# A change to a kernel

A Trainium2 kernel in Tile for eight cores. Each change is traced through the code before it is run; then its result is given, and at the end why.

## The inputs

From the reference program:

~~~python
D_MODEL = 1024
BATCH = 1
SEQ = 512
DEPTH = 2
CHUNK = 64
N_META = 16
N_HEADS_A = 8
HEAD_DIM = 64
D_A = N_HEADS_A * HEAD_DIM
N_IDX_HEADS = 8
IDX_DIM = HEAD_DIM
TOPK_MAX = 256
POOL_WINDOWS = (2, 4, 8, 16)
N_POOL_GROUPS = len(POOL_WINDOWS)
D_B = D_MODEL // 2
POOL_GROUP_DIM = D_B // N_POOL_GROUPS
Q_BLOCK = 128
ROPE_THETA = 10000.0
EPS = 1e-6
NEG_INF = -1e30
IN_WIDTHS = (D_A, HEAD_DIM, HEAD_DIM, D_A, D_B, D_B, N_IDX_HEADS * IDX_DIM, IDX_DIM, N_IDX_HEADS, 2 * D_MODEL)
D_IN = sum(IN_WIDTHS)
kernel_name = 'hybrid_dsa_pool_gated_block'
_drawn_inputs = setup_float32
def setup_float32(seed: int = 0) -> dict:
    key = jax.random.key(0)
    ks = jax.random.split(key, 12)
    def nrm(k, shape, scale):
        return scale * jax.random.normal(k, shape, jnp.float32)
    return {
        'x': nrm(ks[0], (BATCH, SEQ, D_MODEL), 1.0),
        'meta_tokens': nrm(ks[1], (N_META, D_MODEL), 1.0),
        'norm_gain': 1.0 + nrm(ks[2], (DEPTH, D_MODEL), 0.05),
        'w_in': nrm(ks[3], (DEPTH, D_MODEL, D_IN), D_MODEL ** -0.5),
        'q_norm_gain': 1.0 + nrm(ks[4], (DEPTH, HEAD_DIM), 0.05),
        'k_norm_gain': 1.0 + nrm(ks[5], (DEPTH, HEAD_DIM), 0.05),
        'pool_w': nrm(ks[6], (DEPTH, N_POOL_GROUPS, POOL_GROUP_DIM, POOL_GROUP_DIM), POOL_GROUP_DIM ** -0.5),
        'pool_b': nrm(ks[7], (DEPTH, D_B), 0.02),
        'pool_scale': 1.0 + nrm(ks[8], (DEPTH, D_B), 0.1),
        'w_branch_a': nrm(ks[9], (DEPTH, D_A, D_MODEL), D_A ** -0.5),
        'w_branch_b': nrm(ks[10], (DEPTH, D_B, D_MODEL), D_B ** -0.5),
        'w_out': nrm(ks[11], (DEPTH, D_MODEL, D_MODEL), D_MODEL ** -0.5),
    }
def setup_float32(seed=0):
    import zlib
    import numpy as np
    out = dict(_drawn_inputs(seed))
    spreads = {}
    factors = {'q_norm_gain': 8.0, 'k_norm_gain': 8.0, 'pool_b': 6.016}
    for name, (base, spread) in spreads.items():
        noise = np.random.default_rng([zlib.crc32(name.encode()), seed]).standard_normal(out[name].shape)
        drawn = base * np.exp(spread * noise) if base else spread * noise
        out[name] = jnp.asarray(drawn.astype(out[name].dtype))
    for name, factor in factors.items():
        out[name] = (out[name] * factor).astype(out[name].dtype)
    return out
def setup_inputs():
    return {k: jnp.asarray(v).astype(jnp.bfloat16) for k, v in setup_float32(0).items()}
~~~

## The kernel

This version passes the check below.

~~~python
import ml_dtypes
import numpy as np
from concourse import mybir
import concourse.bass as bass
from concourse.dve_ops import TENSOR_TENSOR_REDUCE_ADD_MAX
BF = mybir.dt.bfloat16
F16 = mybir.dt.float16
F32 = mybir.dt.float32
F32R = mybir.dt.float32r
A = mybir.AluOpType
AF = mybir.ActivationFunctionType
GROUPS = [list(range(8))]
NT = 80
EPS = 1e-6
def input_shard_spec():
    return {"x": (None, ("core_a", "core_b", "hbm"), None)}
def _core_tables():
    inv = (1.0 / (np.float32(10000.0) ** (np.arange(0, 64, 2, dtype=np.float32) / np.float32(64)))).astype(np.float32)
    tab = np.zeros((8, 128, 160 + 264), np.float32)
    for c in range(8):
        pos = np.concatenate([16 + 64 * c + np.arange(64), np.arange(16)]).astype(np.float32)
        ang = (pos[:, None] * inv[None, :]).astype(np.float32)
        cos, sin = np.cos(ang).astype(np.float32).T, np.sin(ang).astype(np.float32).T
        tab[c, :, 0:80] = np.concatenate([cos, cos, cos, cos], 0)
        tab[c, :, 80:160] = np.concatenate([sin, sin, sin, sin], 0)
        for half in range(2):
            own = (64 * np.arange(8)[:, None] + 32 * half + np.arange(32)[None, :]).reshape(-1)
            idx = np.concatenate([16 + own, 8 * half + np.arange(8)])
            vis = np.concatenate([own // 64 <= c, np.ones(8, bool)])
            tab[c, 64 * half : 64 * half + 64, 160:] = np.where(vis, -(idx * 1e-30), -1e30)[None, :]
    return tab.reshape(8 * 128, 424)
def _common_tables():
    ident = np.eye(128, dtype=np.float32)
    q = np.arange(128) % 64
    pair = (q[:, None] == q[None, :]).astype(np.float32)
    rot = np.zeros((128, 128), np.float32)
    for b in (0, 64):
        for d in range(32):
            rot[b + d + 32, b + d] = -1.0
            rot[b + d, b + d + 32] = 1.0
    rotd = np.zeros((128, 128), np.float32)
    rotd[0:64, 0:64] = rotd[0:64, 64:128] = rot[0:64, 0:64]
    sel_a, sel_b = pair.copy(), pair.copy()
    sel_a[64:], sel_b[:64] = 0.0, 0.0
    return np.concatenate([ident, sel_a, sel_b, rot, rotd], 1).astype(ml_dtypes.bfloat16)
def _pool_table():
    inv = np.zeros((4, 16), np.float32)
    for g, w in enumerate((2, 4, 8, 16)):
        inv[g] = 1.0 / np.minimum(np.arange(1, 17), w)
    return np.broadcast_to(inv.reshape(1, 64), (128, 64)).astype(np.float32)
def kernel(tc, ins, outs):
    nc = tc.nc
    ctab = nc.inline_tensor(_core_tables(), name="core_tab")
    gtab = nc.inline_tensor(_common_tables(), name="common_tab")
    itab = nc.inline_tensor(_pool_table(), name="pool_tab")
    nc.scalar.preload_act_table_set("natural_log_exp_and_others")
    pid_sp = nc.sync.partition_id()
    pid_g = nc.gpsimd.partition_id()
    with (
        tc.sbuf_pool(name="const", bufs=1) as cst,
        tc.sbuf_pool(name="wts", bufs=1) as wp2,
        tc.sbuf_pool(name="wts1", bufs=1) as wp1,
        tc.sbuf_pool(name="work", bufs=1) as wk,
        tc.sbuf_pool(name="work2", bufs=2) as wk2,
        tc.psum_pool(name="pj", bufs=8) as ppj,
    ):
        w_in = ins["w_in"]
        xr = cst.tile([NT, 1024], BF, name="xr")
        nc.sync.dma_start(out=xr[0:64, :], in_=ins["x"][0])
        nc.sync.dma_start(out=xr[64:80, :], in_=ins["meta_tokens"][:, :])
        def wsrc(l, a, b):
            return w_in[l].rearrange("(k p) n -> p k n", p=128)[:, :, a:b]
        W = [dict(), dict()]
        def load_w(l, key, gate=None):
            d = W[l]
            def hold(t):
                if gate is not None:
                    nc.gpsimd.tensor_copy(t[0:1, 0, 0:1], gate[0:1, 1, 0:1])
            if key == "I":
                t = wp2.tile([128, 8, 584], BF, name="WI")
                hold(t)
                for hf in range(2):
                    nc.sync.dma_start(out=t[:, 4 * hf : 4 * hf + 4, :], in_=wsrc(l, 2176, 2760)[:, 4 * hf : 4 * hf + 4, :])
            elif key == "Q":
                t = wp2.tile([128, 8, 640], BF, name="WQ")
                hold(t)
                nc.sync.dma_start(out=t[:], in_=wsrc(l, 0, 640))
            elif key == "G":
                t = wp2.tile([128, 8, 512], BF, name="WG")
                hold(t)
                nc.sync.dma_start(out=t[:], in_=wsrc(l, 640, 1152))
            elif key == "U":
                t = wp2.tile([128, 8, 1024], BF, name="WU")
                hold(t)
                nc.sync.dma_start(out=t[:, :, 0:512], in_=wsrc(l, 1152, 1664))
                nc.sync.dma_start(out=t[:, :, 512:1024], in_=wsrc(l, 1664, 2176))
            elif key == "M":
                t = wp1.tile([128, 8, 2048], BF, name="WM")
                hold(t)
                for hf in (1, 0):
                    nc.sync.dma_start(out=t[:, :, 1024 * hf : 1024 * hf + 1024], in_=wsrc(l, 2760 + 1024 * hf, 3784 + 1024 * hf))
            elif key == "A":
                t = wp1.tile([128, 4, 1024], BF, name="WA")
                hold(t)
                nc.sync.dma_start(out=t[:], in_=ins["w_branch_a"][l].rearrange("(k p) n -> p k n", p=128))
            elif key == "B":
                t = wp1.tile([128, 4, 1024], BF, name="WB")
                hold(t)
                nc.sync.dma_start(out=t[:], in_=ins["w_branch_b"][l].rearrange("(k p) n -> p k n", p=128))
            elif key == "O":
                t = wp1.tile([128, 8, 1024], BF, name="WO")
                hold(t)
                nc.sync.dma_start(out=t[:], in_=ins["w_out"][l].rearrange("(k p) n -> p k n", p=128))
            d[key] = t
        gb = cst.tile([128, 640], BF, name="gb")
        nc.scalar.dma_start(out=gb[:], in_=gtab[:, :])
        sv = cst.tile([40, 128], BF, name="sv")
        nc.scalar.dma_start(out=sv[0:16, :], in_=ins["norm_gain"].rearrange("l (k p) -> (l k) p", p=128))
        nc.scalar.dma_start(out=sv[16:24, :], in_=ins["pool_b"].rearrange("l (k p) -> (l k) p", p=128))
        nc.scalar.dma_start(out=sv[24:32, :], in_=ins["pool_scale"].rearrange("l (k p) -> (l k) p", p=128))
        for i, nm in enumerate(("q_norm_gain", "k_norm_gain")):
            g = ins[nm]
            r = 32 + 4 * i
            for dup_ in range(2):
                o = 64 * dup_
                nc.gpsimd.dma_start(out=sv[r : r + 2, o : o + 64], in_=g[:, :])
                nc.gpsimd.dma_start(out=sv[r + 2 : r + 4, o : o + 32], in_=g[:, 32:64])
                nc.gpsimd.dma_start(out=sv[r + 2 : r + 4, o + 32 : o + 64], in_=g[:, 0:32])
        load_w(0, "I")
        ct = cst.tile([128, 424], F32, name="ct")
        nc.sync.dma_start(out=ct[:], in_=ctab[bass.ds(pid_sp * 128, 128), :])
        load_w(0, "Q")
        pw = cst.tile([128, 8, 128], BF, name="pw")
        invt = cst.tile([128, 64], F32, name="invt")
        gf = cst.tile([128, 640], F32, name="gf")
        nc.vector.tensor_copy(gf[:], gb[:])
        idb, sel = gb[:, 0:128], (gb[:, 128:256], gb[:, 256:384])
        ident = gf[:, 0:128]
        rot = gf[:, 384:512]
        rotd = gf[0:64, 512:640]
        dup = gf[0:64, 128:256]
        invc = invt[:].rearrange("p (g t) -> p g t", g=4)
        cosT, sinT, vmask = ct[:, 0:80], ct[:, 80:160], ct[:, 160:424]
        id16 = cst.tile([128, 128], F16, name="id16")
        nc.vector.tensor_copy(id16[:], idb)
        onesr = cst.tile([128, 128], F32R, name="onesr")
        nc.vector.memset(onesr[:].bitcast(F32), 1.0 / 1024.0)
        blkr = cst.tile([128, 128], F32R, name="blkr")
        nc.vector.memset(blkr[:].bitcast(F32), 0.0)
        nc.vector.memset(blkr[0:64, 0:64].bitcast(F32), 1.0 / 64.0)
        nc.vector.memset(blkr[64:128, 64:128].bitcast(F32), 1.0 / 64.0)
        ones1 = cst.tile([128, 1], F32, name="ones1")
        nc.vector.memset(ones1[:], 1.0)
        epsc = cst.tile([128, 1], F32, name="epsc")
        nc.vector.memset(epsc[:], EPS)
        QI = cst.tile([128, 8, 128], F32, name="QI")
        nc.gpsimd.memset(QI[:], 0.0)
        QB = cst.tile([128, 4, 160], F32, name="QB")
        nc.gpsimd.memset(QB[:], 0.0)
        U = cst.tile([128, 4, 112], F32, name="U")
        nc.gpsimd.memset(U[:], 0.0)
        ps = ppj.tile([128, 8, NT], BF, name="pj", tag="pj")
        for k in range(8):
            nc.tensor.transpose(ps[:, k, :], xr[:, k * 128 : (k + 1) * 128], idb[0:NT, 0:NT])
        xT = wk2.tile([128, 8, NT], F32, name="xT")
        nc.vector.tensor_copy(xT[:], ps[:])
        ps = ppj.tile([128, 40], BF, name="pj", tag="pj")
        nc.tensor.transpose(ps[:], sv[:], idb[0:40, 0:40])
        vec = cst.tile([128, 40], F32, name="vec")
        nc.vector.tensor_copy(vec[:], ps[:])
        hps = cst.tile([128, 8], F32, name="hps")
        nc.vector.tensor_scalar(out=hps[:], in0=vec[:, 24:32], scalar1=1.0, scalar2=None, op0=A.mult)
        for l in range(2):
            last = l == 1
            Wl = W[l]
            gain = vec[:, 8 * l : 8 * l + 8]
            def bc(ap, n):
                return ap.unsqueeze(1).broadcast_to([ap.shape[0], n, ap.shape[1]])
            sq = wk.tile([128, 8, NT], F32R, name="sq", tag="LS")
            nc.scalar.activation(out=sq[:], in_=xT[:], func=AF.Square)
            xg = wk.tile([128, 8, NT], F32, name="xg", tag="t25b")
            nc.vector.tensor_tensor(out=xg[:], in0=xT[:], in1=gain.unsqueeze(2).broadcast_to([128, 8, NT]), op=A.mult)
            ps = ppj.tile([128, NT], F32, name="pj", tag="pj")
            for k in range(8):
                nc.tensor.matmul(ps[:], lhsT=onesr[:], rhs=sq[:, k, :], start=k == 0, stop=k == 7)
            rstd = wk.tile([128, NT], F32, name="rstd")
            nc.scalar.activation(out=rstd[:], in_=ps[:], func=AF.Ln, bias=epsc[:])
            nc.scalar.activation(out=rstd[:], in_=rstd[:], func=AF.Exp, scale=-0.5)
            h32 = wk.tile([128, 8, NT], F32, name="h32", tag="t25a")
            hi = wk.tile([128, 8, NT], F16, name="hi")
            lo = wk.tile([128, 8, NT], F16, name="lo")
            for hf in range(2):
                s = slice(4 * hf, 4 * hf + 4)
                nc.vector.tensor_tensor(out=h32[:, s, :], in0=xg[:, s, :], in1=bc(rstd[:], 4), op=A.mult)
                nc.scalar.copy(out=hi[:, s, :], in_=h32[:, s, :])
                nc.vector.tensor_tensor(out=lo[:, s, :], in0=h32[:, s, :], in1=hi[:, s, :], op=A.subtract)
            def proj(out, lhs, n=NT, parts=(0, 1)):
                srcs = [(hi, lo)[i] for i in parts]
                tot = 8 * len(srcs)
                i = 0
                for src in srcs:
                    for k in range(8):
                        nc.tensor.matmul(out, lhsT=lhs(k), rhs=src[:, k, 0:n], start=i == 0, stop=i == tot - 1)
                        i += 1
            def cols(Wt, a, n):
                return lambda k: Wt[:, k, a : a + n]
            WI = Wl["I"]
            def kproj(Wt, a, name):
                ps0 = ppj.tile([64, NT], F32, name="pj", tag="pj")
                proj(ps0[:], cols(Wt, a, 64))
                raw = wk.tile([64, NT], F32, name="raw" + name)
                nc.scalar.copy(out=raw[:], in_=ps0[:])
                ps = ppj.tile([128, 2, NT], F32, name="pj", tag="pj")
                nc.tensor.matmul(ps[:, 0, :], lhsT=dup, rhs=raw[:], start=True, stop=True)
                nc.tensor.matmul(ps[:, 1, :], lhsT=rotd, rhs=raw[:], start=True, stop=True)
                return ps
            ps = kproj(WI, 512, "i")
            kr = wk.tile([128, 2, NT], F32, name="kr")
            nc.vector.tensor_tensor(out=kr[:, 0, :], in0=ps[:, 0, :], in1=cosT, op=A.mult)
            nc.vector.tensor_tensor(out=kr[:, 1, :], in0=ps[:, 1, :], in1=sinT, op=A.mult)
            kir = wk.tile([128, 40], F32, name="kir")
            for hf in range(2):
                r = slice(64 * hf, 64 * hf + 64)
                for o, n, b in ((0, 32, 32 * hf), (32, 8, 64 + 8 * hf)):
                    nc.vector.tensor_tensor(out=kir[r, o : o + n], in0=kr[r, 0, b : b + n], in1=kr[r, 1, b : b + n], op=A.add)
            KI = wk.tile([128, 8, 32], F32, name="KI")
            with tc.collective(replica_groups=GROUPS, shared_outs=[KI[:]], sems=1) as cc:
                (recv,) = cc.sems
                cc.remote_dma_broadcast_einops(KI[:], kir[:, 0:32], remote_sem=recv, repeat="R p f -> S p R f")
                cc.wait_inc(recv, 16, acquire=[KI[:]])
            if l == 0:
                load_w(0, "U", gate=KI)
            ps = ppj.tile([128, 2, 4, 64], F32, name="pj", tag="pj")
            qir = wk.tile([128, 4, 64], F32, name="qir")
            for p in range(4):
                proj(ps[:, 0, p, :], cols(WI, 128 * p, 128), n=64)
            nc.scalar.copy(out=qir[:], in_=ps[:, 0])
            nc.tensor.matmul(ps[:, 1].rearrange("p a b -> p (a b)"), lhsT=rot, rhs=qir[:].rearrange("p a b -> p (a b)"), start=True, stop=True)
            qt = wk.tile([128, 2, 4, 64], F32, name="qt", tag="q1")
            nc.vector.tensor_tensor(out=qt[:, 0], in0=qir[:], in1=bc(cosT[:, 0:64], 4), op=A.mult)
            nc.vector.tensor_tensor(out=qt[:, 1], in0=ps[:, 1], in1=bc(sinT[:, 0:64], 4), op=A.mult)
            for hf in range(2):
                r = slice(64 * hf, 64 * hf + 64)
                for par in range(2):
                    i = slice(64 * par, 64 * par + 64)
                    nc.vector.tensor_tensor(out=QI[r, par::2, r], in0=qt[i, 0], in1=qt[i, 1], op=A.add)
            ps0 = ppj.tile([64, 8], F32, name="pj", tag="pj")
            for i, src in enumerate((hi, lo)):
                for k in range(8):
                    nc.tensor.matmul(ps0[:], lhsT=src[:, k, 0:64], rhs=WI[:, k, 576:584], start=i == 0 and k == 0, stop=i == 1 and k == 7)
            wrow = wk.tile([64, 8], F32, name="wrow")
            nc.scalar.copy(out=wrow[:], in_=ps0[:])
            ps = ppj.tile([128, 8], F32, name="pj", tag="pj")
            nc.tensor.matmul(ps[:], lhsT=dup, rhs=wrow[:], start=True, stop=True)
            wcol = wk.tile([128, 8], F32, name="wcol")
            nc.scalar.copy(out=wcol[:], in_=ps[:])
            R = wk.tile([128, 8, 264], F32, name="R", tag="LS")
            spm = ppj.tile([128, 8, 8], F32, name="pj", tag="pj")
            for h in range(8):
                nc.tensor.matmul(spm[:, h, :], lhsT=QI[:, h, :], rhs=kir[:, 32:40], start=True, stop=True)
            nc.scalar.activation(out=R[:, :, 256:264], in_=spm[:], func=AF.Relu)
            S = wk2.tile([128, 264], F32, name="S")
            prev = vmask
            for p in range(4):
                sp = ppj.tile([128, 2, 256], F32, name="pj", tag="pj")
                for j in range(2):
                    nc.tensor.matmul(sp[:, j, :], lhsT=QI[:, 2 * p + j, :], rhs=KI[:].rearrange("p r f -> p (r f)"), start=True, stop=True)
                if p < 3:
                    nc.scalar.activation(out=R[:, 2 * p : 2 * p + 2, 0:256], in_=sp[:], func=AF.Relu)
                else:
                    for j in range(2):
                        nc.scalar.activation(out=R[:, 6 + j, 0:256], in_=sp[:, j, :], func=AF.Relu)
                for j in range(2):
                    h = 2 * p + j
                    S = wk2.tile([128, 264], F32, name="S")
                    nc.vector.scalar_tensor_tensor(out=S[:], in0=R[:, h, :], scalar=wcol[:, h : h + 1], in1=prev, op0=A.mult, op1=A.add)
                    prev = S[:]
            NR = 11
            LN = 8 * NR
            LO = 128 - LN
            sw = wk.tile([128, 264], F32, name="sw")
            m8 = wk.tile([128, LN], F32, name="m8")
            src = S
            for r in range(NR):
                m = m8[:, 8 * r : 8 * r + 8]
                nc.vector.max(out=m, in_=src[:])
                if r < NR - 1:
                    nc.vector.match_replace(out=sw[:], in_to_replace=m, in_values=src[:], imm_value=-3e38)
                    src = sw
            m8x = wk.tile([128, LN], F32, name="m8x")
            nc.vector.tensor_copy(m8x[0:64, :], m8[64:128, :])
            nc.vector.tensor_copy(m8x[64:128, :], m8[0:64, :])
            mm = wk.tile([128, LN - LO + 1], F32, name="mm")
            thr = wk.tile([128, 4], F32, name="thr")
            nc.vector.tensor_tensor(out=mm[:], in0=m8[:, LO - 1 : LN], in1=m8x[:, LO - 1 : LN][:, ::-1], op=A.min)
            nc.vector.reduce_max(out=thr[:, 0:1], in_=mm[:], axis=mybir.AxisListType.X)
            nc.vector.tensor_tensor(out=thr[:, 1:2], in0=m8[:, LN - 1 : LN], in1=thr[:, 0:1], op=A.is_gt)
            pf = ppj.tile([1, 1], F32, name="pj", tag="pj")
            nc.tensor.matmul(pf[:], lhsT=thr[:, 1:2], rhs=ones1[:], start=True, stop=True)
            fl = wk.tile([1, 1], mybir.dt.int32, name="fl")
            nc.vector.tensor_copy(fl[:], pf[:])
            nfl = nc.vector.value_load(fl[0:1, 0:1])
            with tc.If(nfl > 0):
                g8 = wk.tile([128, 128], F32, name="g8")
                g8x = wk.tile([128, 128], F32, name="g8x")
                src = S
                for r in range(16):
                    m = g8[:, 8 * r : 8 * r + 8]
                    nc.vector.max(out=m, in_=src[:])
                    if r < 15:
                        nc.vector.match_replace(out=sw[:], in_to_replace=m, in_values=src[:], imm_value=-3e38)
                        src = sw
                nc.vector.tensor_copy(g8x[0:64, :], g8[64:128, :])
                nc.vector.tensor_copy(g8x[64:128, :], g8[0:64, :])
                nc.vector.tensor_tensor(out=sw[:, 0:127], in0=g8[:, 0:127], in1=g8x[:, 0:127][:, ::-1], op=A.min)
                nc.vector.tensor_tensor(out=sw[:, 127:128], in0=g8[:, 127:128], in1=g8x[:, 127:128], op=A.max)
                nc.vector.reduce_max(out=thr[:, 0:1], in_=sw[:, 0:128], axis=mybir.AxisListType.X)
            nc.vector.tensor_scalar(out=thr[:, 2:3], in0=thr[:, 0:1], scalar1=-1e29, scalar2=None, op0=A.max)
            m2 = wk.tile([128, 264], BF, name="m2")
            nc.vector.tensor_scalar(out=m2[:], in0=S[:], scalar1=thr[:, 2:3], scalar2=-1e30, op0=A.is_lt, op1=A.mult)
            WQ, WU = Wl["Q"], Wl["U"]
            send = wk.tile([128, 128], F32, name="send")
            send16 = send[:].bitcast(F16)
            k2 = wk.tile([128, 4, NT], F32, name="k2")
            ps = kproj(WQ, 512, "k")
            ksq = wk.tile([128, NT], F32R, name="ksq")
            nc.scalar.activation(out=ksq[:], in_=ps[:, 0, :], func=AF.Square)
            ps2 = ppj.tile([128, NT], F32, name="pj", tag="pj")
            nc.tensor.matmul(ps2[:], lhsT=blkr[:], rhs=ksq[:], start=True, stop=True)
            krs = wk.tile([128, NT], F32, name="krs")
            cs = wk.tile([128, 4, NT], F32, name="cs")
            for i in range(2):
                for j, tab in enumerate((cosT, sinT)):
                    col = 32 + 4 * i + 2 * j + l
                    nc.gpsimd.tensor_scalar(out=cs[:, 2 * i + j, :], in0=tab, scalar1=vec[:, col : col + 1], scalar2=None, op0=A.mult)
            nc.scalar.activation(out=krs[:], in_=ps2[:], func=AF.Ln, bias=epsc[:])
            nc.scalar.activation(out=krs[:], in_=krs[:], func=AF.Exp, scale=-0.5)
            nc.vector.tensor_tensor(out=k2[:, 0:2, :], in0=ps[:], in1=cs[:, 2:4, :], op=A.mult)
            nc.vector.tensor_tensor(out=k2[:, 2, :], in0=k2[:, 0, :], in1=k2[:, 1, :], op=A.add)
            nc.vector.tensor_tensor(out=k2[:, 3, :], in0=k2[:, 2, :], in1=krs[:], op=A.mult)
            nc.scalar.copy(out=send[:, 0:64], in_=k2[:, 3, 0:64])
            rest = (0,)
            ps = ppj.tile([64, NT], F32, name="pj", tag="pj")
            proj(ps[:], cols(WQ, 576, 64), parts=rest)
            vT = wk.tile([64, 16], F16, name="vT")
            nc.gpsimd.memset(send[64:128, 64:96], 0.0)
            nc.scalar.copy(out=send16[0:64, 128:192], in_=ps[:, 0:64])
            nc.scalar.copy(out=vT[:], in_=ps[:, 64:80])
            RV = wk.tile([128, 9, 128], F32, name="RV")
            RV16 = RV[:].bitcast(F16)
            ps = ppj.tile([128, 4, NT], F32, name="pj", tag="pj")
            for p in range(4):
                proj(ps[:, p, :], lambda k, p=p: WU[:, k, 128 * p : 128 * p + 128], parts=rest)
            nc.scalar.copy(out=U[:, :, 48:112], in_=ps[:, :, 0:64])
            nc.scalar.copy(out=U[:, :, 16:32], in_=ps[:, :, 64:80])
            nc.scalar.copy(out=send16[:, 192:256].rearrange("p (g t) -> p g t", g=4), in_=ps[:, :, 48:64])
            mu = wk.tile([128, 4, 16], F16, name="mu")
            with tc.collective(replica_groups=GROUPS, shared_outs=[RV[:, 1:9, :]], sems=1) as cc:
                (recv,) = cc.sems
                cc.remote_dma_broadcast_einops(RV[:, 1:9, :], send[:], remote_sem=recv, repeat="R p f -> S p R f")
                cc.wait_inc(recv, 16, acquire=[RV[:, 1:9, :]])
            nc.scalar.copy(out=RV16[:, 0, 192:256].rearrange("p (g t) -> p g t", g=4), in_=ps[:, :, 64:80])
            nc.gpsimd.tensor_copy(U[:, :, 32:48], RV16[:, bass.ds(pid_g, 1), 192:256].rearrange("p o (g t) -> p (o g) t", g=4))
            if l == 0:
                nc.sync.dma_start(out=pw[:], in_=ins["pool_w"].rearrange("l g c d -> c (l g) d"))
                nc.sync.dma_start(out=invt[:], in_=itab[:, :])
                load_w(0, "G", gate=RV)
                load_w(0, "B")
                load_w(0, "M")
                load_w(0, "A")
                load_w(0, "O")
                load_w(1, "I")
                load_w(1, "Q")
                load_w(1, "U")
                load_w(1, "G")
            psq = ppj.tile([128, 4, NT], F32, name="pj", tag="pj")
            for p in range(4):
                proj(psq[:, p, :], lambda k, p=p: WQ[:, k, 128 * p : 128 * p + 128])
            qsq = wk.tile([128, 4, NT], F32R, name="qsq")
            nc.scalar.activation(out=qsq[:], in_=psq[:], func=AF.Square)
            q1 = wk.tile([128, 3, 4, NT], F32, name="q1")
            nc.vector.tensor_tensor(out=q1[:, 0], in0=psq[:], in1=bc(cs[:, 0, :], 4), op=A.mult)
            qraw = wk.tile([128, 4, NT], F32, name="qraw")
            nc.scalar.copy(out=qraw[:], in_=psq[:])
            psr = ppj.tile([128, 4, NT], F32, name="pj", tag="pj")
            nc.tensor.matmul(psr[:].rearrange("p a b -> p (a b)"), lhsT=rot, rhs=qraw[:].rearrange("p a b -> p (a b)"), start=True, stop=True)
            nc.vector.tensor_tensor(out=q1[:, 1], in0=psr[:], in1=bc(cs[:, 1, :], 4), op=A.mult)
            ps2 = ppj.tile([128, 4, NT], F32, name="pj", tag="pj")
            nc.tensor.matmul(ps2[:].rearrange("p a b -> p (a b)"), lhsT=blkr[:], rhs=qsq[:].rearrange("p a b -> p (a b)"), start=True, stop=True)
            qrs = wk.tile([128, 4, NT], F32, name="qrs")
            nc.scalar.activation(out=qrs[:], in_=ps2[:], func=AF.Ln, bias=epsc[:])
            nc.scalar.activation(out=qrs[:], in_=qrs[:], func=AF.Exp, scale=-0.5)
            nc.gpsimd.tensor_tensor(out=q1[:, 2], in0=q1[:, 0], in1=q1[:, 1], op=A.add)
            for h in range(2):
                r = slice(64 * h, 64 * h + 64)
                nc.gpsimd.tensor_tensor(out=QB[r, :, 64 * h : 64 * h + 64], in0=q1[r, 2, :, 0:64], in1=qrs[r, :, 0:64], op=A.mult)
                if not last:
                    nc.gpsimd.tensor_tensor(out=QB[r, :, 128 + 16 * h : 144 + 16 * h], in0=q1[r, 2, :, 64:80], in1=qrs[r, :, 64:80], op=A.mult)
            psv = ppj.tile([128, 5, 64], F16, name="pj", tag="pj")
            V = wk.tile([128, 5, 64], F16, name="V")
            vs = wk.tile([64, 8, 64], F16, name="vs")
            nc.scalar.copy(out=vs[:], in_=RV16[0:64, 1:9, 128:192])
            for t in range(4):
                nc.tensor.transpose(psv[:, t, :], vs[:, 2 * t : 2 * t + 2, :].rearrange("p a b -> p (a b)"), id16[0:64, 0:64])
            nc.tensor.transpose(psv[0:16, 4, :], vT[0:64, :], id16[0:64, 0:64])
            nc.scalar.copy(out=V[:, 0:4, :], in_=psv[:, 0:4, :])
            nc.scalar.copy(out=V[0:16, 4, :], in_=psv[0:16, 4, :])
            LS = wk.tile([128, 4, 528], F32, name="LS")
            lpm = ppj.tile([128, 4, 16], F32, name="pj", tag="pj")
            for p in range(4):
                lp = ppj.tile([128, 512], F32, name="pj", tag="pj")
                qw = QB[:, p, 0:128]
                nc.tensor.matmul(lp[:], lhsT=qw, rhs=RV[:, 1:9, 0:64], start=True, stop=True)
                nc.tensor.matmul(lpm[:, p, :], lhsT=qw, rhs=k2[:, 3, 64:80], start=True, stop=True)
                nc.scalar.copy(out=LS[:, p, 0:512], in_=lp[:])
            nc.scalar.copy(out=LS[:, :, 512:528], in_=lpm[:])
            def sigmoid(out, src):
                nc.scalar.activation(out=out, in_=src, func=AF.Exp, scale=-1.0)
                nc.scalar.activation(out=out, in_=out, func=AF.Ln, bias=1.0)
                nc.scalar.activation(out=out, in_=out, func=AF.Exp, scale=-1.0)
            nt = 64 if last else NT
            def gate(key, off):
                ps = ppj.tile([128, 4, NT], F32, name="pj", tag="pj")
                for p in range(4):
                    proj(ps[:, p, 0:nt], lambda k: Wl[key][:, k, off + 128 * p : off + 128 * p + 128], n=nt, parts=rest)
                th = wk.tile([128, 4, NT], F32, name="th", tag="th")
                sigmoid(th[:, :, 0:nt], ps[:, :, 0:nt])
                sg = wk.tile([128, 4, NT], F32, name="sg" + key)
                nc.vector.tensor_tensor(out=sg[:, :, 0:nt], in0=ps[:, :, 0:nt], in1=th[:, :, 0:nt], op=A.mult)
                return sg
            sgb = gate("U", 512)
            sga = gate("G", 0)
            a1 = wk.tile([128, 4, 112], F32, name="a1")
            a2 = wk.tile([128, 3, 112], F32, name="a2")
            a3 = wk.tile([128, 2, 112], F32, name="a3")
            a4 = wk.tile([128, 1, 112], F32, name="a4")
            gp = nc.gpsimd
            gp.tensor_tensor(out=a1[:, :, 1:112], in0=U[:, :, 1:112], in1=U[:, :, 0:111], op=A.add)
            gp.tensor_tensor(out=a2[:, :, 3:112], in0=a1[:, 1:4, 3:112], in1=a1[:, 1:4, 1:110], op=A.add)
            gp.tensor_tensor(out=a3[:, :, 7:112], in0=a2[:, 1:3, 7:112], in1=a2[:, 1:3, 3:108], op=A.add)
            gp.tensor_tensor(out=a4[:, :, 15:112], in0=a3[:, 1:2, 15:112], in1=a3[:, 1:2, 7:104], op=A.add)
            pm = wk.tile([128, 4, NT], F32, name="pm")
            for g, t in enumerate((a1, a2, a3, a4)):
                gp.tensor_scalar(out=pm[:, g, 0:64], in0=t[:, 0, 48:112], scalar1=0.5 / (1 << g), scalar2=None, op0=A.mult)
                gp.tensor_tensor(out=pm[:, g, 64:80], in0=t[:, 0, 16:32], in1=invc[:, g, :], op=A.mult)
            pooled = wk.tile([128, 4, NT], F16, name="pooled")
            gp.tensor_tensor(out=pooled[:, :, 0:64], in0=pm[:, :, 0:64], in1=U[:, :, 48:112], op=A.subtract)
            gp.tensor_tensor(out=pooled[:, :, 64:80], in0=pm[:, :, 64:80], in1=U[:, :, 16:32], op=A.subtract)
            ps = ppj.tile([128, 4, NT], F32, name="pj", tag="pj")
            for g in range(4):
                nc.tensor.matmul(ps[:, g, :], lhsT=pw[:, 4 * l + g, :], rhs=pooled[:, g, :], start=True, stop=True)
            mx = wk.tile([128, 4, NT], F32, name="mx")
            for g in range(4):
                nc.vector.tensor_scalar(out=mx[:, g, :], in0=ps[:, g, :], scalar1=vec[:, 16 + 4 * l + g : 17 + 4 * l + g], scalar2=hps[:, 4 * l + g : 4 * l + g + 1], op0=A.add, op1=A.mult)
            zb = wk.tile([128, 4, NT], F16, name="zb")
            gp.tensor_tensor(out=zb[:, :, 0:nt], in0=mx[:, :, 0:nt], in1=sgb[:, :, 0:nt], op=A.mult)
            tg = wk.tile([128, 16, NT], F32, name="tg")
            def merge(fs):
                for f0 in fs:
                    ps = ppj.tile([128, 4, NT], F32, name="pj", tag="pj")
                    for j in range(4):
                        proj(ps[:, j, 0:nt], lambda k: Wl["M"][:, k, 128 * (f0 + j) : 128 * (f0 + j) + 128], n=nt, parts=rest)
                    sigmoid(tg[:, f0 : f0 + 4, 0:nt], ps[:, :, 0:nt])
            merge((8, 12, 0, 4))
            zb2 = wk.tile([128, 8, NT], F32, name="zb2", tag="t25b")
            for hf in range(2):
                ps = ppj.tile([128, 4, NT], F32, name="pj", tag="pj")
                for j in range(4):
                    f = 4 * hf + j
                    for k in range(4):
                        nc.tensor.matmul(ps[:, j, 0:nt], lhsT=Wl["B"][:, k, 128 * f : 128 * f + 128], rhs=zb[:, k, 0:nt], start=k == 0, stop=k == 3)
                nc.vector.tensor_tensor(out=zb2[:, 4 * hf : 4 * hf + 4, 0:nt], in0=ps[:, :, 0:nt], in1=tg[:, 8 + 4 * hf : 12 + 4 * hf, 0:nt], op=A.mult)
            if last:
                xrow = wk.tile([64, 1024], F32, name="xrow", tag="q1")
                for hf in range(2):
                    ps = ppj.tile([64, 4, 128], F32, name="pj", tag="pj")
                    for j in range(4):
                        nc.tensor.transpose(ps[:, j, :], xT[:, 4 * hf + j, 0:64], ident)
                    nc.scalar.copy(out=xrow[:, 512 * hf : 512 * hf + 512], in_=ps[:].rearrange("p a b -> p (a b)"))
            MF = ppj.tile([128, 512], F32, name="pj", tag="pj")
            mfm = ppj.tile([128, 16], F32, name="pj", tag="pj")
            for hf in range(2):
                nc.tensor.matmul(MF[:].rearrange("p (r h f) -> p r h f", r=8, h=2)[:, :, hf, :], lhsT=sel[hf], rhs=m2[:, 0:256].rearrange("p (r f) -> p r f", r=8), start=True, stop=True)
                nc.tensor.matmul(mfm[:, 8 * hf : 8 * hf + 8], lhsT=sel[hf], rhs=m2[:, 256:264], start=True, stop=True)
            madd = wk.tile([128, 528], F32, name="madd")
            nc.scalar.copy(out=madd[:, 0:512], in_=MF[:])
            nc.vector.tensor_copy(madd[:, 512:528], mfm[:])
            po = ppj.tile([128, 4, NT], F32, name="pj", tag="pj")
            mq = None
            if not last:
                pm_ = ppj.tile([128, 16], F32, name="pj", tag="pj")
                for p in range(4):
                    qw = QB[:, p, 128:160]
                    nc.tensor.matmul(pm_[32 * p : 32 * p + 32, :], lhsT=qw, rhs=k2[:, 3, 64:80], start=True, stop=True, tile_position=(0, 32 * p))
                st = wk.tile([128, 4], F32, name="mst")
                nc.vector.reduce_max(out=st[:, 0:1], in_=pm_[:], axis=mybir.AxisListType.X)
                nc.vector.tensor_scalar(out=st[:, 1:2], in0=st[:, 0:1], scalar1=-0.125, scalar2=None, op0=A.mult)
                Pm = wk.tile([128, 16], F16, name="Pm")
                nc.scalar.activation(out=Pm[:], in_=pm_[:], func=AF.Exp, scale=0.125, bias=st[:, 1:2], accum_out=st[:, 2:3])
                nc.vector.reciprocal(out=st[:, 3:4], in_=st[:, 2:3])
                dm = wk.tile([128, 128], F16, name="dm")
                nc.vector.tensor_scalar(out=dm[:], in0=id16[:], scalar1=st[:, 3:4], scalar2=None, op0=A.mult)
                pst = ppj.tile([16, 128], F32, name="pj", tag="pj")
                nc.tensor.matmul(pst[:], lhsT=Pm[:], rhs=dm[:], start=True, stop=True)
                PmT = wk.tile([16, 4, 2, 16], F16, name="PmT")
                nc.scalar.copy(out=PmT[:].rearrange("p a b c -> p (a b c)"), in_=pst[:])
                for h in range(2):
                    nc.tensor.matmul(po[64 * h : 64 * h + 64, :, 64:80], lhsT=V[0:16, 4, :], rhs=PmT[:, :, h, :], start=True, stop=True, skip_group_check=True)
            for p in range(4):
                st = wk2.tile([128, 4], F32, name="st")
                Lm = wk2.tile([128, 528], F32, name="Lm")
                nc.vector.custom_op(TENSOR_TENSOR_REDUCE_ADD_MAX, out=Lm[:], in0=LS[:, p, :], in1=madd[:], s0=-3e38, s1=1.0, accum_out=st[:, 0:1])
                nc.vector.tensor_scalar(out=st[:, 1:2], in0=st[:, 0:1], scalar1=-0.125, scalar2=None, op0=A.mult)
                P = wk2.tile([128, 528], F16, name="P")
                nc.scalar.activation(out=P[:], in_=Lm[:], func=AF.Exp, scale=0.125, bias=st[:, 1:2], accum_out=st[:, 2:3])
                nc.vector.reciprocal(out=st[:, 3:4], in_=st[:, 2:3])
                dg = wk2.tile([128, 128], F16, name="dg")
                nc.vector.tensor_scalar(out=dg[:], in0=id16[:], scalar1=st[:, 3:4], scalar2=None, op0=A.mult)
                pt = ppj.tile([128, 4, 128], F32, name="pj", tag="pj")
                ptm = ppj.tile([16, 128], F32, name="pj", tag="pj")
                for t in range(4):
                    nc.tensor.matmul(pt[:, t, :], lhsT=P[:, 128 * t : 128 * t + 128], rhs=dg[:], start=True, stop=True, skip_group_check=True)
                nc.tensor.matmul(ptm[:], lhsT=P[:, 512:528], rhs=dg[:], start=True, stop=True)
                PT = wk2.tile([128, 5, 2, 64], F16, name="PT")
                nc.vector.tensor_copy(PT[:, 0:4].rearrange("p a b c -> p a (b c)"), pt[:])
                nc.scalar.copy(out=PT[0:16, 4].rearrange("p b c -> p (b c)"), in_=ptm[:])
                for h in range(2):
                    o = po[64 * h : 64 * h + 64, p, 0:64]
                    for t in range(4):
                        nc.tensor.matmul(o, lhsT=V[:, t, :], rhs=PT[:, t, h, :], start=t == 0, stop=False, skip_group_check=True)
                    nc.tensor.matmul(o, lhsT=V[0:16, 4, :], rhs=PT[0:16, 4, h, :], start=False, stop=True, skip_group_check=True)
            za = wk.tile([128, 4, NT], F16, name="za")
            nc.vector.scalar_tensor_tensor(out=za[:, :, 0:nt], in0=sga[:, :, 0:nt], scalar=1.0, in1=po[:, :, 0:nt], op0=A.mult, op1=A.mult)
            z = wk.tile([128, 8, NT], F16, name="z")
            za2 = wk.tile([128, 8, NT], F32, name="za2", tag="t25a")
            for hf in range(2):
                ps = ppj.tile([128, 4, NT], F32, name="pj", tag="pj")
                for j in range(4):
                    f = 4 * hf + j
                    for k in range(4):
                        nc.tensor.matmul(ps[:, j, 0:nt], lhsT=Wl["A"][:, k, 128 * f : 128 * f + 128], rhs=za[:, k, 0:nt], start=k == 0, stop=k == 3)
                s = slice(4 * hf, 4 * hf + 4)
                nc.vector.tensor_tensor(out=za2[:, s, 0:nt], in0=ps[:, :, 0:nt], in1=tg[:, s, 0:nt], op=A.mult)
                nc.vector.tensor_tensor(out=z[:, s, 0:nt], in0=za2[:, s, 0:nt], in1=zb2[:, s, 0:nt], op=A.add)
            if not last:
                xn = wk2.tile([128, 8, NT], F32, name="xT")
                for hf in range(2):
                    ps = ppj.tile([128, 4, NT], F32, name="pj", tag="pj")
                    for j in range(4):
                        f = 4 * hf + j
                        for k in range(8):
                            nc.tensor.matmul(ps[:, j, :], lhsT=Wl["O"][:, k, 128 * f : 128 * f + 128], rhs=z[:, k, :], start=k == 0, stop=k == 7)
                    s = slice(4 * hf, 4 * hf + 4)
                    nc.vector.scalar_tensor_tensor(out=xn[:, s, :], in0=ps[:], scalar=1.0, in1=xT[:, s, :], op0=A.mult, op1=A.add)
                xT = xn
                for key in ("M", "A", "B", "O"):
                    load_w(1, key)
            else:
                ofull = wp1.tile([64, 2, 8, 512], BF, name="ofull", tag="WM")
                ob = wk.tile([64, 2, 512], BF, name="ob")
                dst = outs[0][0].rearrange("(r p) f -> p r f", p=64)
                for hf in range(2):
                    ps = ppj.tile([64, 512], F32, name="pj", tag="pj")
                    for k in range(8):
                        nc.tensor.matmul(ps[:], lhsT=z[:, k, 0:64], rhs=Wl["O"][:, k, 512 * hf : 512 * hf + 512], start=k == 0, stop=k == 7)
                    nc.vector.scalar_tensor_tensor(out=ob[:, hf, :], in0=ps[:], scalar=1.0, in1=xrow[:, 512 * hf : 512 * hf + 512], op0=A.mult, op1=A.add)
                    with tc.collective(replica_groups=GROUPS, shared_outs=[ofull[:, hf]], sems=1) as cc:
                        (recv,) = cc.sems
                        cc.remote_dma_broadcast_einops(ofull[:, hf], ob[:, hf, :], remote_sem=recv, repeat="R p f -> S p R f")
                        cc.wait_inc(recv, 16, acquire=[ofull[:, hf]])
                    nc.sync.dma_start(out=dst[:, :, 512 * hf : 512 * hf + 512], in_=ofull[:, hf])
~~~

## The check

Each version is built for the chip and then run in the instruction-level simulator with its race detector on. The run must end, and the outputs must be finite and agree with the reference within bounds. A version can fail by a data race, a semaphore race, a deadlock, NaN or inf, wrong values, a read of memory that it has not written, or a refusal by the build. The simulator fills memory that was never written with NaN and refuses most reads of bytes that still belong to an earlier tile. Tile gives a tile its slot at its first write; tiles of one tag take their slots in the order in which the code first writes them, while other ready work may be reordered; a deadlock over slots is found when the kernel is built.

## Change 1, to the kernel above

~~~diff
--- before.py
+++ after.py
@@ -112,21 +112,22 @@
                 hold(t)
                 nc.sync.dma_start(out=t[:], in_=ins["w_out"][l].rearrange("(k p) n -> p k n", p=128))
             d[key] = t
+        sv0 = cst.tile([16, 128], BF, name="sv0")
+        nc.sync.dma_start(out=sv0[:], in_=ins["norm_gain"].rearrange("l (k p) -> (l k) p", p=128))
         gb = cst.tile([128, 640], BF, name="gb")
         nc.scalar.dma_start(out=gb[:], in_=gtab[:, :])
-        sv = cst.tile([40, 128], BF, name="sv")
-        nc.scalar.dma_start(out=sv[0:16, :], in_=ins["norm_gain"].rearrange("l (k p) -> (l k) p", p=128))
-        nc.scalar.dma_start(out=sv[16:24, :], in_=ins["pool_b"].rearrange("l (k p) -> (l k) p", p=128))
-        nc.scalar.dma_start(out=sv[24:32, :], in_=ins["pool_scale"].rearrange("l (k p) -> (l k) p", p=128))
+        load_w(0, "I")
+        sv = cst.tile([24, 128], BF, name="sv")
+        nc.scalar.dma_start(out=sv[0:8, :], in_=ins["pool_b"].rearrange("l (k p) -> (l k) p", p=128))
+        nc.scalar.dma_start(out=sv[8:16, :], in_=ins["pool_scale"].rearrange("l (k p) -> (l k) p", p=128))
         for i, nm in enumerate(("q_norm_gain", "k_norm_gain")):
             g = ins[nm]
-            r = 32 + 4 * i
+            r = 16 + 4 * i
             for dup_ in range(2):
                 o = 64 * dup_
-                nc.gpsimd.dma_start(out=sv[r : r + 2, o : o + 64], in_=g[:, :])
-                nc.gpsimd.dma_start(out=sv[r + 2 : r + 4, o : o + 32], in_=g[:, 32:64])
-                nc.gpsimd.dma_start(out=sv[r + 2 : r + 4, o + 32 : o + 64], in_=g[:, 0:32])
-        load_w(0, "I")
+                nc.scalar.dma_start(out=sv[r : r + 2, o : o + 64], in_=g[:, :])
+                nc.scalar.dma_start(out=sv[r + 2 : r + 4, o : o + 32], in_=g[:, 32:64])
+                nc.scalar.dma_start(out=sv[r + 2 : r + 4, o + 32 : o + 64], in_=g[:, 0:32])
         ct = cst.tile([128, 424], F32, name="ct")
         nc.sync.dma_start(out=ct[:], in_=ctab[bass.ds(pid_sp * 128, 128), :])
         load_w(0, "Q")
@@ -164,12 +165,11 @@
             nc.tensor.transpose(ps[:, k, :], xr[:, k * 128 : (k + 1) * 128], idb[0:NT, 0:NT])
         xT = wk2.tile([128, 8, NT], F32, name="xT")
         nc.vector.tensor_copy(xT[:], ps[:])
-        ps = ppj.tile([128, 40], BF, name="pj", tag="pj")
-        nc.tensor.transpose(ps[:], sv[:], idb[0:40, 0:40])
         vec = cst.tile([128, 40], F32, name="vec")
-        nc.vector.tensor_copy(vec[:], ps[:])
-        hps = cst.tile([128, 8], F32, name="hps")
-        nc.vector.tensor_scalar(out=hps[:], in0=vec[:, 24:32], scalar1=1.0, scalar2=None, op0=A.mult)
+        for o, n, t in ((0, 16, sv0), (16, 24, sv)):
+            ps = ppj.tile([128, n], BF, name="pj", tag="pj")
+            nc.tensor.transpose(ps[:], t[:], idb[0:n, 0:n])
+            nc.vector.tensor_copy(vec[:, o : o + n], ps[:])
         for l in range(2):
             last = l == 1
             Wl = W[l]
@@ -254,70 +254,6 @@
             nc.tensor.matmul(ps[:], lhsT=dup, rhs=wrow[:], start=True, stop=True)
             wcol = wk.tile([128, 8], F32, name="wcol")
             nc.scalar.copy(out=wcol[:], in_=ps[:])
-            R = wk.tile([128, 8, 264], F32, name="R", tag="LS")
-            spm = ppj.tile([128, 8, 8], F32, name="pj", tag="pj")
-            for h in range(8):
-                nc.tensor.matmul(spm[:, h, :], lhsT=QI[:, h, :], rhs=kir[:, 32:40], start=True, stop=True)
-            nc.scalar.activation(out=R[:, :, 256:264], in_=spm[:], func=AF.Relu)
-            S = wk2.tile([128, 264], F32, name="S")
-            prev = vmask
-            for p in range(4):
-                sp = ppj.tile([128, 2, 256], F32, name="pj", tag="pj")
-                for j in range(2):
-                    nc.tensor.matmul(sp[:, j, :], lhsT=QI[:, 2 * p + j, :], rhs=KI[:].rearrange("p r f -> p (r f)"), start=True, stop=True)
-                if p < 3:
-                    nc.scalar.activation(out=R[:, 2 * p : 2 * p + 2, 0:256], in_=sp[:], func=AF.Relu)
-                else:
-                    for j in range(2):
-                        nc.scalar.activation(out=R[:, 6 + j, 0:256], in_=sp[:, j, :], func=AF.Relu)
-                for j in range(2):
-                    h = 2 * p + j
-                    S = wk2.tile([128, 264], F32, name="S")
-                    nc.vector.scalar_tensor_tensor(out=S[:], in0=R[:, h, :], scalar=wcol[:, h : h + 1], in1=prev, op0=A.mult, op1=A.add)
-                    prev = S[:]
-            NR = 11
-            LN = 8 * NR
-            LO = 128 - LN
-            sw = wk.tile([128, 264], F32, name="sw")
-            m8 = wk.tile([128, LN], F32, name="m8")
-            src = S
-            for r in range(NR):
-                m = m8[:, 8 * r : 8 * r + 8]
-                nc.vector.max(out=m, in_=src[:])
-                if r < NR - 1:
-                    nc.vector.match_replace(out=sw[:], in_to_replace=m, in_values=src[:], imm_value=-3e38)
-                    src = sw
-            m8x = wk.tile([128, LN], F32, name="m8x")
-            nc.vector.tensor_copy(m8x[0:64, :], m8[64:128, :])
-            nc.vector.tensor_copy(m8x[64:128, :], m8[0:64, :])
-            mm = wk.tile([128, LN - LO + 1], F32, name="mm")
-            thr = wk.tile([128, 4], F32, name="thr")
-            nc.vector.tensor_tensor(out=mm[:], in0=m8[:, LO - 1 : LN], in1=m8x[:, LO - 1 : LN][:, ::-1], op=A.min)
-            nc.vector.reduce_max(out=thr[:, 0:1], in_=mm[:], axis=mybir.AxisListType.X)
-            nc.vector.tensor_tensor(out=thr[:, 1:2], in0=m8[:, LN - 1 : LN], in1=thr[:, 0:1], op=A.is_gt)
-            pf = ppj.tile([1, 1], F32, name="pj", tag="pj")
-            nc.tensor.matmul(pf[:], lhsT=thr[:, 1:2], rhs=ones1[:], start=True, stop=True)
-            fl = wk.tile([1, 1], mybir.dt.int32, name="fl")
-            nc.vector.tensor_copy(fl[:], pf[:])
-            nfl = nc.vector.value_load(fl[0:1, 0:1])
-            with tc.If(nfl > 0):
-                g8 = wk.tile([128, 128], F32, name="g8")
-                g8x = wk.tile([128, 128], F32, name="g8x")
-                src = S
-                for r in range(16):
-                    m = g8[:, 8 * r : 8 * r + 8]
-                    nc.vector.max(out=m, in_=src[:])
-                    if r < 15:
-                        nc.vector.match_replace(out=sw[:], in_to_replace=m, in_values=src[:], imm_value=-3e38)
-                        src = sw
-                nc.vector.tensor_copy(g8x[0:64, :], g8[64:128, :])
-                nc.vector.tensor_copy(g8x[64:128, :], g8[0:64, :])
-                nc.vector.tensor_tensor(out=sw[:, 0:127], in0=g8[:, 0:127], in1=g8x[:, 0:127][:, ::-1], op=A.min)
-                nc.vector.tensor_tensor(out=sw[:, 127:128], in0=g8[:, 127:128], in1=g8x[:, 127:128], op=A.max)
-                nc.vector.reduce_max(out=thr[:, 0:1], in_=sw[:, 0:128], axis=mybir.AxisListType.X)
-            nc.vector.tensor_scalar(out=thr[:, 2:3], in0=thr[:, 0:1], scalar1=-1e29, scalar2=None, op0=A.max)
-            m2 = wk.tile([128, 264], BF, name="m2")
-            nc.vector.tensor_scalar(out=m2[:], in0=S[:], scalar1=thr[:, 2:3], scalar2=-1e30, op0=A.is_lt, op1=A.mult)
             WQ, WU = Wl["Q"], Wl["U"]
             send = wk.tile([128, 128], F32, name="send")
             send16 = send[:].bitcast(F16)
@@ -430,6 +366,71 @@
                 return sg
             sgb = gate("U", 512)
             sga = gate("G", 0)
+            with tc.high_priority():
+                spm = ppj.tile([128, 8, 8], F32, name="pj", tag="pj")
+                for h in range(8):
+                    nc.tensor.matmul(spm[:, h, :], lhsT=QI[:, h, :], rhs=kir[:, 32:40], start=True, stop=True)
+                S = wk2.tile([128, 264], F32, name="S")
+                prev = vmask
+                for p in range(4):
+                    sp = ppj.tile([128, 2, 256], F32, name="pj", tag="pj")
+                    for j in range(2):
+                        nc.tensor.matmul(sp[:, j, :], lhsT=QI[:, 2 * p + j, :], rhs=KI[:].rearrange("p r f -> p (r f)"), start=True, stop=True)
+                    R = wk2.tile([128, 2, 264], F32, name="R", tag="Lm")
+                    nc.scalar.activation(out=R[:, :, 256:264], in_=spm[:, 2 * p : 2 * p + 2, :], func=AF.Relu)
+                    if p < 3:
+                        nc.scalar.activation(out=R[:, :, 0:256], in_=sp[:], func=AF.Relu)
+                    else:
+                        for j in range(2):
+                            nc.scalar.activation(out=R[:, j, 0:256], in_=sp[:, j, :], func=AF.Relu)
+                    for j in range(2):
+                        h = 2 * p + j
+                        S = wk2.tile([128, 264], F32, name="S")
+                        nc.vector.scalar_tensor_tensor(out=S[:], in0=R[:, j, :], scalar=wcol[:, h : h + 1], in1=prev, op0=A.mult, op1=A.add)
+                        prev = S[:]
+                NR = 11
+                LN = 8 * NR
+                LO = 128 - LN
+                sw = wk.tile([128, 264], F32, name="sw")
+                m8 = wk.tile([128, LN], F32, name="m8")
+                src = S
+                for r in range(NR):
+                    m = m8[:, 8 * r : 8 * r + 8]
+                    nc.vector.max(out=m, in_=src[:])
+                    if r < NR - 1:
+                        nc.vector.match_replace(out=sw[:], in_to_replace=m, in_values=src[:], imm_value=-3e38)
+                        src = sw
+                m8x = wk.tile([128, LN], F32, name="m8x")
+                nc.vector.tensor_copy(m8x[0:64, :], m8[64:128, :])
+                nc.vector.tensor_copy(m8x[64:128, :], m8[0:64, :])
+                mm = wk.tile([128, LN - LO + 1], F32, name="mm")
+                thr = wk.tile([128, 4], F32, name="thr")
+                nc.vector.tensor_tensor(out=mm[:], in0=m8[:, LO - 1 : LN], in1=m8x[:, LO - 1 : LN][:, ::-1], op=A.min)
+                nc.vector.reduce_max(out=thr[:, 0:1], in_=mm[:], axis=mybir.AxisListType.X)
+                nc.vector.tensor_tensor(out=thr[:, 1:2], in0=m8[:, LN - 1 : LN], in1=thr[:, 0:1], op=A.is_gt)
+                pf = ppj.tile([1, 1], F32, name="pj", tag="pj")
+                nc.tensor.matmul(pf[:], lhsT=thr[:, 1:2], rhs=ones1[:], start=True, stop=True)
+                fl = wk.tile([1, 1], mybir.dt.int32, name="fl")
+                nc.vector.tensor_copy(fl[:], pf[:])
+            nfl = nc.vector.value_load(fl[0:1, 0:1])
+            with tc.If(nfl > 0):
+                g8 = wk.tile([128, 128], F32, name="g8")
+                g8x = wk.tile([128, 128], F32, name="g8x")
+                src = S
+                for r in range(16):
+                    m = g8[:, 8 * r : 8 * r + 8]
+                    nc.vector.max(out=m, in_=src[:])
+                    if r < 15:
+                        nc.vector.match_replace(out=sw[:], in_to_replace=m, in_values=src[:], imm_value=-3e38)
+                        src = sw
+                nc.vector.tensor_copy(g8x[0:64, :], g8[64:128, :])
+                nc.vector.tensor_copy(g8x[64:128, :], g8[0:64, :])
+                nc.vector.tensor_tensor(out=sw[:, 0:127], in0=g8[:, 0:127], in1=g8x[:, 0:127][:, ::-1], op=A.min)
+                nc.vector.tensor_tensor(out=sw[:, 127:128], in0=g8[:, 127:128], in1=g8x[:, 127:128], op=A.max)
+                nc.vector.reduce_max(out=thr[:, 0:1], in_=sw[:, 0:128], axis=mybir.AxisListType.X)
+            nc.vector.tensor_scalar(out=thr[:, 2:3], in0=thr[:, 0:1], scalar1=-1e29, scalar2=None, op0=A.max)
+            m2 = wk.tile([128, 264], BF, name="m2")
+            nc.vector.tensor_scalar(out=m2[:], in0=S[:], scalar1=thr[:, 2:3], scalar2=-1e30, op0=A.is_lt, op1=A.mult)
             a1 = wk.tile([128, 4, 112], F32, name="a1")
             a2 = wk.tile([128, 3, 112], F32, name="a2")
             a3 = wk.tile([128, 2, 112], F32, name="a3")
@@ -451,7 +452,7 @@
                 nc.tensor.matmul(ps[:, g, :], lhsT=pw[:, 4 * l + g, :], rhs=pooled[:, g, :], start=True, stop=True)
             mx = wk.tile([128, 4, NT], F32, name="mx")
             for g in range(4):
-                nc.vector.tensor_scalar(out=mx[:, g, :], in0=ps[:, g, :], scalar1=vec[:, 16 + 4 * l + g : 17 + 4 * l + g], scalar2=hps[:, 4 * l + g : 4 * l + g + 1], op0=A.add, op1=A.mult)
+                nc.vector.tensor_scalar(out=mx[:, g, :], in0=ps[:, g, :], scalar1=vec[:, 16 + 4 * l + g : 17 + 4 * l + g], scalar2=vec[:, 24 + 4 * l + g : 25 + 4 * l + g], op0=A.add, op1=A.mult)
             zb = wk.tile([128, 4, NT], F16, name="zb")
             gp.tensor_tensor(out=zb[:, :, 0:nt], in0=mx[:, :, 0:nt], in1=sgb[:, :, 0:nt], op=A.mult)
             tg = wk.tile([128, 16, NT], F32, name="tg")
~~~

### Trace

1. The hunks in order.
 - Hunk 1: new tile `sv0` [16,128] in `cst`, loaded on the sync queue. `sv` shrinks from 40 to 24 rows. `load_w(0, "I")` moves earlier. The q/k gain DMAs move from gpsimd to scalar, with rows at `r = 16 + 4 * i`.
 - Hunk 2: one 40-row transpose becomes two, 16 and 24 rows, into `vec` columns. `hps` is removed. Two "pj" PSUM tiles replace one.
 - Hunk 3: the indexer scores, top-k search, `tc.If` and `m2` are removed from their place before `WQ, WU`.
 - Hunk 4: the same block is put after `sga = gate("G", 0)`, mostly under `tc.high_priority()`. `R` becomes four `wk2` tiles [128,2,264] with `tag="Lm"`, and the old `tag="LS"` use goes.
 - Hunk 5: `scalar2` of `mx` reads `vec[:, 24 + 4 * l + g ...]` in place of `hps`.

2. Rows of `sv`: pool_b is 16 rows [l k] times 128? `D_B` is 512, so k=4 and l=2, giving 8 rows at 0:8. pool_scale fills 8:16. q gain: r=16, rows 16:18 and 18:20; k gain: r=20, rows 20:22 and 22:24. All 24 rows are written in both halves: o=0 covers 0:64 and o=64 covers 64:128, the swapped rows by two 32-column pieces each. norm_gain has 2·8=16 rows in `sv0`.

3. Columns of `vec`: the loop `for o, n, t in ((0, 16, sv0), (16, 24, sv))` writes 0:16 and 16:40. pool_b lands at 16:24, pool_scale at 24:32, q at 32:36, k at 36:40. The readers are `gain = vec[:, 8 * l : 8 * l + 8]`, `col = 32 + 4 * i + 2 * j + l`, `vec[:, 16 + 4 * l + g ...]` and `vec[:, 24 + 4 * l + g ...]`. For i=1, j=1, l=1 the column is 39, which is k's swapped row for layer 1 at `sv` row 23: r+2+1=23. The mapping is the same as before. The last scale read is 24+4+3=31, inside pool_scale.

4. Is the transpose legal? `ps` is [128, n] BF with input BF, so the output dtype matches the input. Widths 16 and 24 are even, unit step, so the PSUM page's pairing of 2-byte slots, as the Trainium skill describes it, lands each element at its own address. The identity is `idb[0:n, 0:n]`, n partitions, matching the input's. Closed.

5. Is `hps` equal to `vec[:, 24:32]`? `hps` was `vec[:, 24:32]` times 1.0, F32. Both scalars of the `mx` operation are now [128,1] F32 from one tile, thus one dtype, which is what the Trainium skill's Vector scalar-operand rule asks for. No other printed line names `hps`. Closed by `op0=A.mult` with `scalar1=1.0`.

6. DMA moves. The q/k gains are BF to BF, with no cast, so the scalar queue is legal; nothing needs the gpsimd form. The destinations are disjoint, and `sv0` is on sync before `gb` on scalar. Tile supplies the waits before the transposes. `load_w(0, "I")` uses the closure `load_w`, which is defined above, with `gate=None`; `d["I"]` is set before `Wl["I"]`. Closed.

7. Names used by the moved block. `QI`, `kir`, `KI`, `wcol`, `vmask` and `ones1` exist earlier; none is rewritten between the old and the new place within one layer. `KI` is single-buffered in `wk`, and the next layer's `KI` is written by the next collective. Can the remote write of layer 1 reach a core still reading layer 0's `KI`? The collective declares `shared_outs=[KI[:]]`, as with the passing place. What protects a core still reading is its own readiness signal, and the Tile page says of a collective's ready signals that its peers wait for them. Reads of layer 0's `KI` by the `sp` matmuls now come later, after the `RV` collective, but still precede the layer 1 `KI` collective in program order, and that one depends on the slot's release. Does that produce a cycle? Layer 0's `sp` needs only layer 0's data. No cycle is seen.

8. `l == 0` uses `gate=KI` and `gate=RV` copies: `hold` reads `gate[0:1, 1, 0:1]`, unaffected by where `sp` reads.

9. Slot order of tag "Lm". In `wk2`, bufs=2, the users are now R0, R1, R2, R3 and then `Lm` 0..3 under name "Lm", whose default tag is "Lm". R is 2·264·4 = 2112 bytes; `Lm` is 528·4 = 2112 bytes. Same size. R0's readers are the `scalar_tensor_tensor` of h=0,1; R2 needs R0 free. The first write of R is `R[:, :, 256:264]` by scalar, then `R[:, :, 0:256]`. Both finish before the next trip in the order the code writes. R2's write waits on `S` steps for p=0, which need R0, `wcol` and `prev`. No loop. `Lm` p=0 waits for R2's readers, which precede `m2`, and `madd` needs `m2` anyway. Closed.

10. `S` in `wk2`, bufs=2. The initial `S = wk2.tile(...)` before the p loop is never written, as before, so it takes no slot. Then S0..S7 alternate; S2 reuses S0's slot after S1 reads it. The final S7 is read by `max`, `match_replace`, the `If` and `m2`. Layer 1's S0 takes S6's slot, S1 takes S7's after layer 0's `m2`. Closed.

11. Tag "LS": now `sq` and `LS` share it, where `R` sat between. Is `sq` smaller? `sq` is 8·80·4 = 2560 bytes; `LS` 4·528·4 = 8448; `R` was 8448. `LS` is first written after `sq`'s matmuls; layer 1's `sq` waits for layer 0's `LS` readers. In order. Closed.

12. PSUM tag "pj" with 8 banks. Is every tile still released? In the moved block: `spm` (one bank, 256 bytes) stays alive through p=3, since `spm[:, 2 * p : 2 * p + 2, :]` is read each trip; `sp` four times at 2048 bytes each, one bank; `pf`. Live at that time: the two gates' `ps` finish with `sg`; q's tiles finish earlier. `po`, `MF`, `mfm` come later. At most `spm` plus a few `sp`. Allocation in code order: tiles are first written in written order. Does `high_priority` let `spm` overtake the earlier pj tiles? The order of first writes within a tag follows the code, so the block cannot take banks ahead. Could a pj tile before the block wait on anything inside it? `kproj`, `psq`, `psv`, `lp`, gate `ps` need `hi`/`lo`, weights, `RV`; none needs `thr` or `m2`. Closed.

13. PSUM bits. `spm`: eight matmuls each `start=True` into disjoint columns, none accumulating; the clear by each later start does not alter data. The `pf` case is likewise single. `sp` has two columns of 256, each start=True. Closed.

14. The `If`. `nfl` is loaded by vector from `fl`, which is written inside the high-priority block and depended on by data. `value_load` sits outside the priority block, immediately before `tc.If`, as before. Inside: `g8` 16 rounds of `max`, `sw` written for `r<15`. `sw` was written in the non-If part with 10 replaces. Final `thr[:, 0:1]` is written by either path. `src` and `m`, `r`, `p`, `h` are Python names; does a later closure capture them? `gate`'s lambda uses `p` when called at once; `rest`, `th` unaffected. `hi`/`lo` are captured by `proj` and are not rebound. The old block bound `src` and `S` likewise. After the block, `g, t in enumerate(...)` rebinds freshly.

15. Does `sigmoid` or `gate` bind something that `load_w` uses? Inner `gate` is a local function of `kernel`, while `load_w` has a parameter `gate`; separate. `load_w(1, key)` defaults to None. Closed.

16. Numeric sense. The `R` slice for j is `R[:, j, :]` with head h=2p+j; `spm[:, 2*p:2*p+2]` fills columns 256:264 of the same heads. Widths 2×8 match. p=0: heads 0,1; p=2: 4,5; p=3: 6,7, split. The sum order over h is unchanged, hence same S bits. `m2` is written before `MF` reads it. `QI` zeros outside the diagonal blocks are written by memset and remain. Layer 1's `QI` writes wait for layer 0's `spm`/`sp` reads.

17. Weights. Does the order of vector work stall the loads? `load_w(1, "I")` waits on `WI` readers: q, k and `ps0`, all before. `load_w(1, "U")` and `load_w(1, "G")` are traced before gates "U" and "G" of layer 0 read `Wl["U"]`. They allocate new tiles with the same tag and bufs=1; the first write waits on release of the earlier tile, whose readers include the later gate. The sync queue then holds `WI`1, `WQ`1, `WU`1, `WG`1; nothing the moved block needs is behind them: `KI`, `kir`, `ct` are loaded earlier. pool weights `pw` and `invt` precede. Layer 0's M, A, B, O loads precede too. Closed.

18. Space. `sv0` adds 256 bytes per partition and `hps` goes (32 bytes); `R` adds nothing since "Lm" already is 2112. Growth is small. `tc.high_priority()` is a builder context without a printed definition; its use as a context with no arguments rests on the builder.

19. Weighing: rows, columns, slots and banks all close. The riskiest new access is `R` with `tag="Lm"`, closed by its equal 2112 bytes and by `madd` needing `m2`, which follows every R read. Next is the later read of `KI`, closed by program order before layer 1's collective on the same tile tag. The forecast is a pass.

Verdict before the run: it passes the check (chance of passing: 85 in 100).

### Result

The version passed the check.

## Why change 1 passed

A near version deadlocked:

~~~text
concourse.bass_interp.DeadlockException: Deadlock detected!
Tile WM_1256 (needed by I-1257, InstDMACopy from kernel.py::101) is waiting for a slot of tag 'WM' (without tag= or offset=, a tile's tag is its name) of pool 'wts1' (bufs=1); all of that tag's slots are held by WM_453.
Tile WA_1259 (needed by I-1260, InstDMACopy from kernel.py::105) is waiting for a slot of tag 'WA' (without tag= or offset=, a tile's tag is its name) of pool 'wts1' (bufs=1); all of that tag's slots are held by WA_456.
[cut]
~~~

From that version to this one:

~~~diff
--- before.py
+++ after.py
@@ -368,9 +368,7 @@
             sga = gate("G", 0)
             with tc.high_priority():
-                R = wk.tile([128, 8, 264], F32, name="R", tag="LS")
                 spm = ppj.tile([128, 8, 8], F32, name="pj", tag="pj")
                 for h in range(8):
                     nc.tensor.matmul(spm[:, h, :], lhsT=QI[:, h, :], rhs=kir[:, 32:40], start=True, stop=True)
-                nc.scalar.activation(out=R[:, :, 256:264], in_=spm[:], func=AF.Relu)
                 S = wk2.tile([128, 264], F32, name="S")
                 prev = vmask
@@ -379,13 +377,15 @@
                     for j in range(2):
                         nc.tensor.matmul(sp[:, j, :], lhsT=QI[:, 2 * p + j, :], rhs=KI[:].rearrange("p r f -> p (r f)"), start=True, stop=True)
+                    R = wk2.tile([128, 2, 264], F32, name="R", tag="Lm")
+                    nc.scalar.activation(out=R[:, :, 256:264], in_=spm[:, 2 * p : 2 * p + 2, :], func=AF.Relu)
                     if p < 3:
-                        nc.scalar.activation(out=R[:, 2 * p : 2 * p + 2, 0:256], in_=sp[:], func=AF.Relu)
+                        nc.scalar.activation(out=R[:, :, 0:256], in_=sp[:], func=AF.Relu)
                     else:
                         for j in range(2):
-                            nc.scalar.activation(out=R[:, 6 + j, 0:256], in_=sp[:, j, :], func=AF.Relu)
+                            nc.scalar.activation(out=R[:, j, 0:256], in_=sp[:, j, :], func=AF.Relu)
                     for j in range(2):
                         h = 2 * p + j
                         S = wk2.tile([128, 264], F32, name="S")
-                        nc.vector.scalar_tensor_tensor(out=S[:], in0=R[:, h, :], scalar=wcol[:, h : h + 1], in1=prev, op0=A.mult, op1=A.add)
+                        nc.vector.scalar_tensor_tensor(out=S[:], in0=R[:, j, :], scalar=wcol[:, h : h + 1], in1=prev, op0=A.mult, op1=A.add)
                         prev = S[:]
                 NR = 11
~~~

The weak spot is where `R` gets its slot. Scores feed `S`, `S` feeds `m2`, `m2` feeds `madd`, and only then does the `custom_op` read `LS[:, p, :]`. The block now comes after `LS` is written, so `R` must not need `LS`'s slot.

`R = wk2.tile([128, 2, 264], F32, name="R", tag="Lm")` keeps it right. Each `R` is read by two `scalar_tensor_tensor` operations, which free it for the second next `R`. The first `Lm` takes `R2`'s slot after its reads; no `R` waits on a later `Lm` of its layer.

The near version had `tag="LS"` in `wk`, `bufs=1`. First writes then run `sq`, `LS`, `R`: `R` waits for `LS`'s readers, which wait for `madd`, hence `R`. Rule, from the stated behaviour of Tile: a tag's slots follow the code's write order.

The printed lines name only WM and WA, and the rest is cut. That `R` and `LS` are the pair at the root follows from the code, and the two versions differ only in `R`'s tile and the lines that use it. WM_453 plausibly stays held because `pf` needs the scores, and `merge`'s "pj" tiles come after `pf`; the `WA` readers come later still.

The original also had `tag="LS"`, but wrote and consumed `R` before `LS`.

The trace in hindsight. The forecast was right. Step 9 decided it: `R0` to `R3` and then `Lm` rotate through two slots, and `madd` needs `m2` anyway. Step 11 saw that `R` left "LS" but did not draw out the cycle that a stay would have made; step 19 gives the equal 2112 bytes beside the dependence order, and the order is what prevents the wait.

One slip: step 17 has both gates read `Wl["U"]`, while `gate("G", 0)` reads `Wl["G"]`; its conclusion holds. The sizes 2560, 8448, 2112 and 256 recount correctly.

Step 7 rested partly on unprinted ready signals for `KI`, and step 18 on the unprinted `tc.high_priority()`. The pass settles both for the simulator only; a chip run is not run.

To carry over. When a block moves past the first write of another tile sharing its one-slot tag, check whether that tile's last reader needs the block's result; if so the two wait on each other, and one cure is to give the moved tile a tag whose earlier holders finish without it.
